# Transformer layer with sparse attention, retention and top-four expert feed-forward

A Trainium2 kernel in Tile, and a series of changes to it. Each change is traced through the code, then its result is given.

The kernel projects a modulated input, runs indexed sparse attention and a decayed retention branch, and combines both through an output projection. A router then picks four of 32 experts per token, and a fully unrolled loop gathers tokens with one-hot matmuls, applies each expert and scatters the results into `acc`. Expert weights stream through buffers of the pool `ring` that `slot()` hands out in a fixed order, while activations, the first layer norm's rows and expert outputs live in the pool `mk`. Tile derives the waits from reads and writes and gives a slot of a tag to a tile at its first write. A runtime `tc.If` runs `overflow` for tokens beyond an expert's 64 places, and a hand-ordered tail handles the last expert, the final normalisation and the stores.

## The inputs

The reference program's inputs, by name, type and shape:

~~~text
x: float32 [1, 256, 1024]
c: float32 [1, 1024]
rel_bias: float32 [32, 8]
w_ada: float32 [1, 1024, 6144]
b_ada: float32 [1, 6144]
w_in: float32 [1, 1024, 3140]
ret_norm_g: float32 [1, 512]
w_out: float32 [1, 1024, 1024]
ln1_g: float32 [1, 1024]
ln1_b: float32 [1, 1024]
w_router: float32 [1, 1024, 32]
b_router: float32 [1, 32]
w_gate_up: float32 [1, 32, 1024, 2048]
b_gate_up: float32 [1, 32, 2048]
w_down: float32 [1, 32, 1024, 1024]
b_down: float32 [1, 32, 1024]
ln2_g: float32 [1, 1024]
ln2_b: float32 [1, 1024]
~~~

## The kernel

This version passes the check below.

~~~python
import math
from contextlib import ExitStack
import numpy as np
import concourse.bass as bass
import concourse.tile as tile
from concourse import mybir
F32 = mybir.dt.float32
F32R = mybir.dt.float32r
I32 = mybir.dt.int32
AF = mybir.ActivationFunctionType
OP = mybir.AluOpType
AX = mybir.AxisListType
SEQ, D, H = 256, 1024, 8
E, FF, CAP = 32, 1024, 64
NEG, PICKED, PAD = -1.0e30, -3.0e38, 3.0e38
ALPHA = 2.0 ** 0.25
EPS = 1e-5
RING = 6
MODS = 2
SPLIT = 192
ROUNDS = 19
def constants():
    f = np.float32
    i = np.arange(128)
    ident = np.eye(128, dtype=f)
    flip = ident[::-1].copy()
    below = (i[:, None] < i[None, :]).astype(f)
    acausal = np.where(i[None, :] > i[:, None], f(NEG), f(0))
    inv = (f(1.0) / (f(10000.0) ** (np.arange(0, 128, 2, dtype=f) / f(128)))).astype(f)
    ang = (np.arange(SEQ, dtype=f)[:, None] * inv[None, :]).astype(f).T
    cos = np.concatenate([np.cos(ang), np.cos(ang)]).astype(f)
    sin = np.concatenate([np.sin(ang), -np.sin(ang)]).astype(f)
    cst = np.concatenate([ident, flip, below, acausal, cos, sin], 1)
    u = 255 - np.arange(384)
    n = np.maximum(u, 0)
    nf = np.maximum(n, 1).astype(f)
    large = 16 + (np.log(nf / f(16)) / f(math.log(8.0)) * f(16)).astype(np.int32)
    bucket = np.where(n < 16, n, np.minimum(large, 31))
    hot = np.zeros((33, 384), f)
    hot[bucket, np.arange(384)] = 1
    hot[:, u < 0] = 0
    hot[32, u < 0] = 1
    lg = np.log(1.0 - 2.0 ** (-5.0 - np.arange(4)))
    dec = np.zeros((1, 4 * 384))
    for h in range(4):
        dec[0, h * 384:h * 384 + 256] = np.exp(lg[h] * np.arange(256)) * 128 ** -0.5
        dec[0, h * 384 + 256:(h + 1) * 384] = np.exp(-lg[h] * i)
    return {"cst": cst.astype(f), "hot": hot, "dec": dec.astype(f)}
def layer(ctx, tc, t, out):
    nc = tc.nc
    V, A, G, T = nc.vector, nc.scalar, nc.gpsimd, nc.tensor
    keep = ctx.enter_context(tc.tile_pool(name="keep", bufs=1))
    ring = ctx.enter_context(tc.tile_pool(name="ring", bufs=RING))
    psum = ctx.enter_context(tc.tile_pool(name="psum", bufs=2, space=bass.MemoryType.PSUM))
    dram = ctx.enter_context(tc.tile_pool(name="dram", bufs=1, space=bass.MemoryType.DRAM))
    pre = ExitStack()
    wk = pre.enter_context(tc.tile_pool(name="wk", bufs=1))
    def ps(tag, shape=(128, 512), name=None):
        return psum.tile(list(shape), F32, name=name or "ps_" + tag, tag=tag, bufs=4 if tag == "g" else 2)
    def mm(o, l, r, start=True, stop=True):
        T.matmul(o, l, r, start=start, stop=stop)
    def sb(name, *shape, pool=None, dt=F32, bufs=1, tag=None):
        return (pool or wk).tile(list(shape), dt, name=name, tag=tag or name, bufs=bufs)
    load = nc.sync.dma_start
    small = A.dma_start
    def spare(name, i, dt=F32):
        return ring.tile([128, 2048], dt, name=name, tag=f"x{i}", bufs=1)
    def rtile():
        return ring.tile([128, 2048], F32, name="w", tag="w", bufs=RING)
    scr7 = spare("scr7", 7).rearrange("p (i c) -> p i c", i=4)
    scr8, scr9, scr10 = spare("scr8", 8), spare("scr9", 9), spare("scr10", 10)
    scr6 = spare("scr6", 6)
    ident = sb("ident", 128, 128, pool=keep)
    small(out=ident, in_=t["cst"][:, 0:128])
    c8 = sb("c8", 8, 128)
    small(out=c8, in_=t["c"].rearrange("o (k p) -> (o k) p", p=128))
    rel = sb("rel", 33, H)
    V.memset(rel[32:33], NEG)
    small(out=rel[0:32], in_=t["rel_bias"])
    hot = scr7[0:33, 0, 0:384]
    small(out=hot, in_=t["hot"])
    ones = sb("ones", 128, 128, pool=keep)
    G.memset(ones, 1.0)
    slots = sb("slots", 128, CAP, pool=keep)
    G.iota(slots, pattern=[[1, CAP]], base=1, channel_multiplier=0, allow_small_or_imprecise_dtypes=True)
    epsc = sb("epsc", 128, 1, pool=keep)
    G.memset(epsc, EPS)
    sg = sb("sg", 8, 128)
    A.activation(sg, c8, AF.Silu)
    pc = ps("t")
    T.transpose(pc[:, 0:8], sg, ident[0:8, 0:8])
    cT = sb("cT", 128, 8, 32)
    V.tensor_copy(cT, pc[:, 0:8, None].to_broadcast([128, 8, 32]))
    mods, b_ada = {}, {}
    def mod_bias(part):
        b_ada[part] = sb("b_ada", 128, 512)
        G.memset(b_ada[part], 0.0)
        small(out=b_ada[part][0:128:32], in_=t["b_ada"][0, part * 2048:(part + 1) * 2048].rearrange("(a b) -> a b", b=512))
    def mod_step(part, k):
        if k == 0:
            mods[part] = ps("s", name="pm")
        pm = mods[part]
        w = rtile()
        load(out=w, in_=t["w_ada"][0, k * 128:(k + 1) * 128, part * 2048:(part + 1) * 2048])
        for j in range(4):
            mm(pm[32 * j:32 * j + 32], cT[:, k], w[:, j * 512:(j + 1) * 512], k == 0, k == 7)
    def mod_row(part):
        row = sb("modrow", 128, 512, pool=keep)
        V.tensor_add(row, mods[part], b_ada[part])
        return row
    def mod_cols(row, lo, n):
        pt = ps("t", (128, 4, 128), name="pmt")
        for b in range(4):
            T.transpose(pt[:, b], row[:, b * 128:(b + 1) * 128], ident)
        col = sb(f"mc{lo}{n}", 128, n, 4, bufs=2)
        V.tensor_copy(col, pt.rearrange("p b (j q) -> p j b q", q=32)[:, lo:lo + n, :, 0])
        return col
    def bcast_row(dst, row, j, add):
        pb = ps("t", name="pb")
        mm(pb, ident[:, 32 * j:32 * j + 1].to_broadcast([128, 128]), row)
        V.tensor_scalar(dst, pb, add, None, op0=OP.add)
    mod_bias(0)
    pf = ps("t")
    mm(pf[0:8, 0:384], rel, hot)
    f8 = scr7[0:8, 1, 0:384]
    V.tensor_copy(f8, pf[0:8, 0:384])
    fd = dram.tile([8, 384], F32, name="fd")
    nc.gpsimd.dma_start(out=fd, in_=f8)
    hank = sb("hank", 128, H, 256, tag="k8a")
    fap = fd[:]
    nc.gpsimd.dma_start(out=hank, in_=bass.AP(tensor=fap.tensor, offset=fap.offset, ap=[[1, 128], [384, H], [1, 256]]))
    dec = scr9[0:1, 0:1536]
    small(out=dec, in_=t["dec"])
    decay = scr8[:, 0:1024].rearrange("p (h c) -> p h c", h=4)
    for h in range(4):
        pd = ps("t", name="pd")
        mm(pd[:, 0:256], dec[:, h * 384 + 256:(h + 1) * 384], dec[:, h * 384:h * 384 + 256])
        A.activation(decay[:, h], pd[:, 0:256], AF.Copy)
    G.affine_select(decay[:, :, 0:128], decay[:, :, 0:128], pattern=[[0, 4], [1, 128]], base=0,
                    channel_multiplier=-1, compare_op=OP.is_ge, fill=0.0)
    ret_g = scr7[0:1, 2]
    small(out=ret_g, in_=t["ret_norm_g"])
    retg = scr9[:, 1536:2048]
    pb = ps("t")
    mm(pb, ones[0:1, :], ret_g)
    A.activation(retg, pb, AF.Copy)
    ln8 = sb("ln8", 16, 128)
    small(out=ln8[0:8], in_=t["ln1_g"].rearrange("o (k p) -> (o k) p", p=128))
    small(out=ln8[8:16], in_=t["ln1_b"].rearrange("o (k p) -> (o k) p", p=128))
    lnc = sb("lnc", 128, 16)
    pb = ps("t")
    T.transpose(pb[:, 0:16], ln8, ident[0:16, 0:16])
    A.activation(lnc, pb[:, 0:16], AF.Copy)
    cst = sb("cst", 128, 896)
    small(out=cst, in_=t["cst"][:, 128:1024])
    flip, below, acausal = cst[:, 0:128], cst[:, 128:256], cst[:, 256:384]
    cos, sin = cst[:, 384:640], cst[:, 640:896]
    xn = []
    for k in range(8):
        mod_step(0, k)
        if k in (3, 4):
            xs = sb(f"x{k - 3}", 128, D)
            load(out=xs, in_=t["x"][0, (k - 3) * 128:(k - 2) * 128, :])
            xn.append(xs)
    xT = []
    for b in range(8):
        if b % 2 == 0:
            xT.append(ps("g", (128, 2, 256), name="xT"))
        for s in range(2):
            T.transpose(xT[b // 2][:, b % 2, s * 128:(s + 1) * 128], xn[s][:, b * 128:(b + 1) * 128], ident)
    bias = sb("bias", 128, H, 256, pool=keep, tag="nn")
    for h in range(0, H, 2):
        pb = ps("t", (128, 2, 256), name="pbias")
        mm(pb, flip, hank[:, h:h + 2])
        A.activation(bias[:, h:h + 2], pb, AF.Copy)
    row = mod_row(0)
    ca = mod_cols(row, 0, 4)
    sha = ca[:, 0:2].rearrange("p a b -> p (a b)")
    sc1 = sb("sc1", 128, 8)
    V.tensor_scalar(sc1, ca[:, 2:4].rearrange("p a b -> p (a b)"), 1.0, None, op0=OP.add)
    hh = spare("hh", 0, F32R).rearrange("p (k t) -> p k t", k=8)
    hl = spare("hl", 1, F32R).rearrange("p (k t) -> p k t", k=8)
    for b in range(8):
        src = xT[b // 2][:, b % 2]
        if b % 2 == 0:
            f2 = sb("hfull", 128, 2, 256, bufs=2, tag="zT")
        f = f2[:, b % 2]
        A.activation(f, src, AF.Identity, bias=sha[:, b:b + 1], scale=sc1[:, b:b + 1])
        V.tensor_copy(hh[:, b], f)
        V.tensor_sub(hl[:, b], f, hh[:, b].bitcast(F32))
    queue = [(p, k) for p in (1, 2) for k in range(8)]
    def mod_next(n=1):
        for p, k in queue[:n]:
            mod_step(p, k)
        del queue[:n]
    nsplit = [0]
    def split(w, views):
        i = nsplit[0]
        nsplit[0] += 1
        hi = spare("whi", 2 + 2 * (i % 2), F32R)
        lo = spare("wlo", 3 + 2 * (i % 2), F32R)
        for src, dst in views:
            A.activation(dst(hi), src, AF.Copy)
            (G if i % 4 == 3 and i < 13 else V).tensor_tensor(dst(lo), src, dst(hi).bitcast(F32), op=OP.subtract)
        return hi, lo
    def w_in(c0, n):
        w = rtile()
        wv = w[:, 0:8 * n].rearrange("p (k c) -> p k c", k=8)
        load(out=wv, in_=t["w_in"][0, :, c0:c0 + n].rearrange("(k p) c -> p k c", p=128))
        hi, lo = split(w, [(w[:, 0:8 * n], lambda d: d[:, 0:8 * n])])
        return [d[:, 0:8 * n].rearrange("p (k c) -> p k c", k=8) for d in (hi, lo)]
    def w_in_q(r):
        w = rtile()
        wv = w.rearrange("p (k g c) -> p k g c", k=8, g=2)
        for g in range(2):
            load(out=wv[:, :, g], in_=t["w_in"][0, :, 256 * g + 64 * r:256 * g + 64 * r + 128]
                 .rearrange("(k p) c -> p k c", p=128))
        hi, lo = split(w, [(wv[:, :, :, 64 * b:64 * b + 64],
                            lambda d, b=b: d.rearrange("p (b k g c) -> p b k g c", b=2, k=8, g=2)[:, b])
                           for b in range(2)])
        return [d.rearrange("p (b k c) -> p b k c", b=2, k=8) for d in (hi, lo)]
    def proj_t(po, w, c0, m):
        hi, lo = w
        for k in range(8):
            mm(po, hi[:, k, c0:c0 + m], hh[:, k], k == 0, False)
            mm(po, hi[:, k, c0:c0 + m], hl[:, k], False, False)
        for k in range(8):
            mm(po, lo[:, k, c0:c0 + m], hh[:, k], False, k == 7)
    def proj_n(po, w, s):
        hi, lo = w
        ss = slice(s * 128, (s + 1) * 128)
        for k in range(8):
            mm(po, hh[:, k, ss], hi[:, k], k == 0, False)
            mm(po, hl[:, k, ss], hi[:, k], False, False)
        for k in range(8):
            mm(po, hh[:, k, ss], lo[:, k], False, k == 7)
    w = w_in(1024, 68)
    pk = ps("g")
    proj_t(pk[0:68, 0:256], w, 0, 68)
    w = w_in(768, 256)
    idx = scr6[:, 0:1024].rearrange("p (i c) -> p i c", i=4)
    kiT = idx[:, 2]
    V.tensor_copy(kiT[0:64], pk[0:64, 0:256])
    V.tensor_copy(kiT[64:128], pk[0:64, 0:256])
    wiT = idx[0:4, 3]
    A.activation(wiT, pk[64:68, 0:256], AF.Copy)
    pq = ps("g", (128, 2, 256), name="pq")
    for b in range(2):
        proj_t(pq[:, b], w, b * 128, 128)
    qiT = idx[:, 0:2]
    A.activation(qiT, pq, AF.Copy)
    pw = ps("t")
    for s in range(2):
        T.transpose(pw[:, 4 * s:4 * s + 4], wiT[:, s * 128:(s + 1) * 128], ident[0:4, 0:4])
    wi = sb("wi", 128, 8)
    V.tensor_scalar(wi, pw[:, 0:8], 0.0625, None, op0=OP.mult)
    score = []
    for s in range(2):
        n = 128 * (s + 1)
        rel_s = []
        for half in range(2):
            p_ = ps("g", (128, 2, 256), name="psc")
            for b in range(2):
                mm(p_[:, b, 0:n], qiT[half * 64:half * 64 + 64, b, s * 128:(s + 1) * 128],
                   kiT[half * 64:half * 64 + 64, 0:n])
            r = scr7[:, 2 * s + half].rearrange("p (b c) -> p b c", b=2)
            A.activation(r[:, :, 0:n], p_[:, :, 0:n], AF.Relu)
            rel_s.append(r)
        sc = sb(f"score{s}", 128, n)
        if s:
            G.memset(sc[:, 0:128], 0.0)
        G.tensor_copy(sc[:, n - 128:n], acausal)
        for h in range(4):
            V.scalar_tensor_tensor(sc, rel_s[h % 2][:, h // 2, 0:n], wi[:, 4 * s + h:4 * s + h + 1], sc,
                                   op0=OP.mult, op1=OP.add)
        score.append(sc)
        for r in range(8):
            best = sb("best", 128, 8, bufs=2)
            V.max(best, sc)
            V.match_replace(sc, best, sc, PICKED)
        V.tensor_scalar(sc, sc, PICKED, NEG, op0=OP.not_equal, op1=OP.mult)
    qaT = sb("qaT", 128, 4, 256, tag="k4a")
    for r in range(0, 4, 2):
        hi, lo = w_in_q(r)
        pq = ps("g", (128, 2, 256), name="pq")
        for b in range(2):
            proj_t(pq[:, b], (hi[:, b], lo[:, b]), 0, 128)
        A.activation(qaT[:, r:r + 2], pq, AF.Copy)
    mod_next()
    w = w_in(512, 256)
    pk = ps("g", (128, 2, 256), name="pk")
    for b in range(2):
        proj_t(pk[:, b], w, 128 * b, 128)
    kva = scr8[:, 1024:1536].rearrange("p (b c) -> p b c", b=2)
    A.activation(kva, pk, AF.Copy)
    kaT = kva[:, 0]
    pv = ps("t", name="pv")
    for s in range(2):
        T.transpose(pv[:, s * 128:(s + 1) * 128], kva[:, 1, s * 128:(s + 1) * 128], ident)
    va = sb("va", 128, 2, 128)
    A.activation(va, pv[:, 0:256].rearrange("p (s c) -> p s c", s=2), AF.Copy)
    rot = sb("rot", 128, 2, 4, 256, tag="k8c")
    def rotary(dst, c0, m):
        for b2 in range(2):
            mod_next(MODS)
            w = w_in(c0 + 256 * b2, 256)
            pr = ps("g", (128, 2, 256), name="pr")
            for b in range(2):
                proj_t(pr[:, b], w, b * 128, 128)
            a = scr8[:, 1536:2048].rearrange("p (b c) -> p b c", b=2)
            V.tensor_mul(a, pr, cos[:, None, :].to_broadcast([128, 2, 256]))
            o = dst[:, 2 * b2:2 * b2 + 2]
            V.tensor_mul(o[0:64], pr[64:128], sin[64:128, None, :].to_broadcast([64, 2, 256]))
            V.tensor_mul(o[64:128], pr[0:64], sin[0:64, None, :].to_broadcast([64, 2, 256]))
            G.tensor_add(o, o, a)
        return dst
    pt_ = [m[:, 0:1536].rearrange("p (r c) -> p r c", r=4) for m in (scr9, scr10)]
    def softmax(s, r):
        n = 128 * (s + 1)
        for g in range(2):
            hs = slice(64 * g, 64 * g + 64)
            h = 4 * g + r
            bm = scr7[:, g].rearrange("p (b c) -> p b c", b=2)
            G.tensor_add(bm[:, :, 0:n], bias[:, h:h + 2, 256 - n:256], score[s][:, None, :].to_broadcast([128, 2, n]))
            pl = ps("g", (128, 2, 256), name="pl")
            for b in range(2):
                mm(pl[:, b, 0:n], qaT[hs, r + b, s * 128:(s + 1) * 128], kaT[hs, 0:n])
            lg = scr7[:, 2 + g].rearrange("p (b c) -> p b c", b=2)
            V.scalar_tensor_tensor(lg[:, :, 0:n], pl[:, :, 0:n], 0.125, bm[:, :, 0:n], op0=OP.mult, op1=OP.add)
            mx = sb("mx", 128, 2, bufs=2)
            V.tensor_reduce(mx, lg[:, :, 0:n], axis=AX.X, op=OP.max, negate=True)
            sm = sb("sm", 128, 2, bufs=2)
            for b in range(2):
                A.activation(lg[:, b, 0:n], lg[:, b, 0:n], AF.Exp, bias=mx[:, b:b + 1], scale=1.0,
                             accum_out=sm[:, b:b + 1])
            V.reciprocal(sm, sm)
            for b in range(2):
                V.tensor_scalar(lg[:, b, 0:n], lg[:, b, 0:n], sm[:, b:b + 1], None, op0=OP.mult)
            pp = ps("t", (128, 2, 256), name="pp")
            for b in range(2):
                for k in range(s + 1):
                    T.transpose(pp[:, b, k * 128:(k + 1) * 128], lg[:, b, k * 128:(k + 1) * 128], ident)
            c0 = 0 if s == 0 else 128
            A.activation(pt_[g][:, r:r + 2, c0:c0 + n], pp[:, :, 0:n], AF.Copy)
    qrT = rotary(rot[:, 0], 1092, 0)
    softmax(0, 0)
    softmax(0, 2)
    krT = rotary(rot[:, 1], 1604, 2)
    softmax(1, 0)
    softmax(1, 2)
    vr = scr6[:, 0:1024].rearrange("p (s c) -> p s c", s=2)
    gr = scr6[:, 1024:2048].rearrange("p (s c) -> p s c", s=2)
    for b in range(2):
        mod_next(MODS)
        w = w_in(2116 + 256 * b, 256)
        pv = ps("g", (128, 2, 256), name="pv")
        for s in range(2):
            proj_n(pv[:, s], w, s)
        A.activation(vr[:, :, 256 * b:256 * b + 256], pv, AF.Copy)
    for b in range(2):
        mod_next(MODS)
        w = w_in(2628 + 256 * b, 256)
        pv = ps("g", (128, 2, 256), name="pv")
        for s in range(2):
            proj_n(pv[:, s], w, s)
        A.activation(gr[:, :, 256 * b:256 * b + 256], pv, AF.Silu)
    for s in range(2):
        G.tensor_mul(gr[:, s], gr[:, s], retg)
    ch = sb("ch", 128, 8, 256, tag="k8a", dt=F32R)
    pos = []
    for r in range(0, 4, 2):
        po = ps("g", (128, 2, 256), name="po")
        for b in range(2):
            for g in range(2):
                o = po[64 * g:64 * g + 64, b]
                mm(o, va[:, 0, 64 * g:64 * g + 64], pt_[g][:, r + b, 0:256], True, False)
                mm(o[:, 128:256], va[:, 1, 64 * g:64 * g + 64], pt_[g][:, r + b, 256:384], False, True)
        pos.append(po)
    at = scr9[:, 0:1536].rearrange("p (h c) -> p h c", h=4)
    for h in range(0, 4, 2):
        pa = ps("g", (128, 2, 256), name="pa")
        for b in range(2):
            mm(pa[:, b], krT[:, h + b, 0:128], qrT[:, h + b])
        V.tensor_mul(at[:, h:h + 2, 0:256], pa, decay[:, h:h + 2])
    pa = ps("g", (128, 4, 128), name="pa")
    for h in range(4):
        mm(pa[:, h], krT[:, h, 128:256], qrT[:, h, 128:256])
    V.tensor_mul(at[:, :, 256:384], pa, decay[:, :, 0:128])
    cl = sb("cl", 128, 8, 256, dt=F32R, tag="k8c")
    def cat(k, src):
        A.activation(ch[:, k:k + 2], src, AF.Copy)
        V.tensor_sub(cl[:, k:k + 2], src, ch[:, k:k + 2].bitcast(F32))
    for i in range(2):
        cat(2 * i, pos[i])
    rn = scr10[:, 0:1024].rearrange("p (s c) -> p s c", s=2)
    for s in range(2):
        po = ps("g", (128, 4, 128), name="po")
        for h in range(4):
            mm(po[:, h], at[:, h, s * 128:(s + 1) * 128], vr[:, 0, h * 128:(h + 1) * 128], True, s == 0)
            if s:
                mm(po[:, h], at[:, h, 256:384], vr[:, 1, h * 128:(h + 1) * 128], False, True)
        st = sb("st", 128, 4, 6, bufs=2)
        mv = sb("mv", 128, 4, 2, bufs=2)
        for h in range(4):
            V.bn_stats(st[:, h], po[:, h])
            V.bn_aggr(mv[:, h], st[:, h])
        sd = sb("sd", 128, 4, bufs=2)
        A.activation(sd, mv[:, :, 1], AF.Sqrt, bias=epsc)
        V.reciprocal(sd, sd)
        for h in range(4):
            V.tensor_scalar(rn[:, s, h * 128:(h + 1) * 128], po[:, h], mv[:, h, 0:1], sd[:, h:h + 1],
                            op0=OP.subtract, op1=OP.mult)
        V.tensor_mul(rn[:, s], rn[:, s], gr[:, s])
    nn = sb("nn", 128, 2, D, pool=keep, tag="nn")
    mod_bias(1)
    rowb = mod_row(1)
    mod_bias(2)
    cb = mod_cols(rowb, 2, 2)
    ga = sb("ga", 128, D, tag="k4a")
    for j in range(2):
        bcast_row(ga[:, j * 512:(j + 1) * 512], rowb, j, 1.0)
    mod_next(16)
    w_rt = sb("w_rt", 128, 8, E)
    small(out=w_rt, in_=t["w_router"][0].rearrange("(k p) e -> p k e", p=128))
    b_rt = sb("b_rt", 1, E)
    small(out=b_rt, in_=t["b_router"])
    wo = []
    for r in range(0, 4, 2):
        w = rtile()
        wv = w.rearrange("p (b c) -> p b c", b=2)
        for g in range(2):
            load(out=wv[64 * g:64 * g + 64],
                 in_=t["w_out"][0, 256 * g + 64 * r:256 * g + 64 * (r + 2), :].rearrange("(b p) c -> p b c", p=64))
        wo.append(w)
    for h in range(0, 4, 2):
        w = rtile()
        load(out=w.rearrange("p (b c) -> p b c", b=2), in_=t["w_out"][0, 512 + 128 * h:512 + 128 * (h + 2), :]
             .rearrange("(b p) c -> p b c", p=128))
        wo.append(w)
    b_gu = sb("b_gu", 128, 512, pool=keep)
    small(out=b_gu, in_=t["b_gate_up"][0].rearrange("e (a b) -> (e a) b", b=512))
    rows_ = sb("rows_", 128, 512, pool=keep)
    b_dn = rows_[0:64]
    small(out=b_dn, in_=t["b_down"][0].rearrange("e (a b) -> (e a) b", b=512))
    for i, n in enumerate(("ln1_g", "ln1_b", "ln2_g", "ln2_b")):
        small(out=rows_[64 + 2 * i:66 + 2 * i], in_=t[n].rearrange("o (a b) -> (o a) b", b=512))
    rowc = mod_row(2)
    cc = mod_cols(rowc, 0, 2)
    ha = sb("ha", 128, 8, pool=keep)
    hb = sb("hb", 128, 8, pool=keep)
    tmp8 = sb("tmp8", 128, 8)
    V.tensor_scalar(tmp8, cc.rearrange("p a b -> p (a b)"), 1.0, None, op0=OP.add)
    V.tensor_mul(ha, tmp8, lnc[:, 0:8])
    V.tensor_mul(hb, tmp8, lnc[:, 8:16])
    V.tensor_add(hb, hb, cb.rearrange("p a b -> p (a b)"))
    w_ha = sb("w_ha", 128, 8, E)
    V.tensor_tensor(w_ha, w_rt, ha[:, :, None].to_broadcast([128, 8, E]), op=OP.mult)
    def out_proj(ks, s, j):
        ss, js = slice(s * 128, (s + 1) * 128), slice(j * 512, (j + 1) * 512)
        for k in ks:
            hi, lo = [d.rearrange("p (b c) -> p b c", b=2)[:, k % 2, js] for d in wos[k // 2]]
            mm(pz[s][j], ch[:, k, ss], hi, k == 0, False)
            mm(pz[s][j], cl[:, k, ss], hi, False, False)
            mm(pz[s][j], ch[:, k, ss], lo, False, k == 7)
    def out_all(k2):
        for s in range(2):
            for j in range(2):
                out_proj((2 * k2, 2 * k2 + 1), s, j)
    def split_wo(k2):
        wos.append(split(wo[k2], [(wo[k2], lambda d: d)]))
    pz = [[ps("g", name="pz") for _ in range(2)] for _ in range(2)]
    wos = []
    split_wo(0)
    split_wo(1)
    out_all(0)
    for h in (0, 2):
        pp = ps("t", (128, 2, 256), name="pp")
        for b in range(2):
            for s in range(2):
                T.transpose(pp[:, b, s * 128:(s + 1) * 128], rn[:, s, (h + b) * 128:(h + b + 1) * 128], ident)
        cat(4 + h, pp)
    split_wo(2)
    out_all(1)
    split_wo(3)
    out_all(2)
    part = sb("part", 128, 2, E)
    V.tensor_reduce(part[:, 0], w_ha.rearrange("p k e -> p e k"), axis=AX.X, op=OP.add)
    w_hb = sb("w_hb", 128, 8, E)
    V.tensor_tensor(w_hb, w_rt, hb[:, :, None].to_broadcast([128, 8, E]), op=OP.mult)
    V.tensor_reduce(part[:, 1], w_hb.rearrange("p k e -> p e k"), axis=AX.X, op=OP.add)
    pw = ps("s", (128, 2, 256), name="pw")
    mm(pw[:, 0, 0:E], ones, part[:, 0])
    mm(pw[:, 1, 0:E], ones, part[:, 1], True, False)
    mm(pw[:, 1, 0:E], ones[0:1, :], b_rt, False, True)
    sums = sb("sums", 128, 2, E)
    A.activation(sums, pw[:, :, 0:E], AF.Copy)
    lgt = sb("lgt", 128, 2, 36, pool=keep)
    G.memset(lgt[:, :, 0:4], PAD)
    top = sb("top", 128, 2, 8, pool=keep)
    rest = sb("rest", 128, 2, 36, pool=keep)
    msk = sb("msk", 128, 2, E, pool=keep)
    for s in range(2):
        st = sb("lst", 128, 2, 6, bufs=2)
        pr = ps("s")
        z = nn[:, s]
        for j in range(2):
            js = slice(j * 512, (j + 1) * 512)
            out_proj((6, 7), s, j)
            V.tensor_mul(z[:, js], pz[s][j], ga[:, js])
            V.scalar_tensor_tensor(z[:, js], xn[s][:, js], ALPHA, z[:, js], op0=OP.mult, op1=OP.add)
            pn = ps("t", (128, 4, 128), name="pn")
            for b in range(4):
                T.transpose(pn[:, b], z[:, j * 512 + b * 128:j * 512 + (b + 1) * 128], ident)
            zT = sb("zT", 128, 4, 128, bufs=2)
            A.activation(zT, pn, AF.Copy)
            V.bn_stats(st[:, j], z[:, js])
            for b in range(4):
                k = 4 * j + b
                mm(pr[:, 0:E], zT[:, b], w_ha[:, k], k == 0, k == 7)
        mv = sb("lmv", 128, 2, bufs=2)
        V.bn_aggr(mv, st)
        sd = sb("lsd", 128, 2, bufs=2)
        A.activation(sd[:, 0:1], mv[:, 1:2], AF.Sqrt, bias=epsc)
        V.reciprocal(sd[:, 0:1], sd[:, 0:1])
        V.tensor_scalar(sd[:, 1:2], mv[:, 0:1], -1.0, None, op0=OP.mult)
        lraw = sb("lraw", 128, E, bufs=2)
        V.scalar_tensor_tensor(lraw, sums[:, 0], sd[:, 1:2], pr[:, 0:E], op0=OP.mult, op1=OP.add)
        V.scalar_tensor_tensor(lgt[:, s, 4:36], lraw, sd[:, 0:1], sums[:, 1], op0=OP.mult, op1=OP.add)
        V.max(top[:, s], lgt[:, s])
        V.match_replace(rest[:, s], top[:, s], lgt[:, s], PICKED)
        V.tensor_scalar(msk[:, s], rest[:, s, 4:36], PICKED, None, op0=OP.is_equal)
        V.tensor_mul(sd[:, 1:2], sd[:, 0:1], sd[:, 1:2])
        A.activation(z, z, AF.Identity, bias=sd[:, 1:2], scale=sd[:, 0:1])
    prk = ps("s", (128, 2, 256), name="prk")
    mm(prk[:, 0, 0:E], below, msk[:, 0])
    mm(prk[:, 1, 0:E], ones, msk[:, 0], True, False)
    mm(prk[:, 1, 0:E], below, msk[:, 1], False, True)
    rk = sb("rk", 128, 2, E, pool=keep)
    V.scalar_tensor_tensor(rk, prk[:, :, 0:E], 1.0, msk, op0=OP.add, op1=OP.mult)
    gate = sb("gate", 128, 2, E, pool=keep)
    def finish_routing():
        nv0 = sb("nv0", 128, 2, pool=keep)
        den = sb("den", 128, 2, pool=keep)
        V.tensor_scalar(nv0, top[:, :, 4], -1.0, None, op0=OP.mult)
        for s in range(2):
            A.activation(gate[:, s], lgt[:, s, 4:36], AF.Exp, bias=nv0[:, s:s + 1], scale=1.0)
            V.scalar_tensor_tensor(gate[:, s], gate[:, s], 1.0, msk[:, s], op0=OP.mult, op1=OP.mult,
                                   accum_out=den[:, s:s + 1])
        V.reciprocal(den, den)
        for s in range(2):
            V.tensor_scalar(gate[:, s], gate[:, s], den[:, s:s + 1], None, op0=OP.mult)
        V.scalar_tensor_tensor(late, rk, float(CAP) + 0.5, gate, op0=OP.is_gt, op1=OP.mult)
        nc.gpsimd.dma_start(out=late_d.rearrange("(s p) e -> p s e", p=128), in_=late)
        most = sb("most", 128, 1, pool=keep)
        V.tensor_reduce(most, rk, axis=AX.XY, op=OP.max)
        pm = ps("s")
        T.transpose(pm[0:1, 0:128], most, ident)
        V.tensor_reduce(most[0:1], pm[0:1, 0:128], axis=AX.X, op=OP.max)
        V.tensor_scalar(over, most[0:1], float(CAP) + 0.5, None, op0=OP.is_gt)
    late = sb("late", 128, 2, E, pool=keep)
    late_d = dram.tile([256, E], F32, name="late_d")
    over = sb("over", 1, 1, pool=keep, dt=I32)
    gf = sb("gf", 128, D, pool=keep)
    pre.close()
    mk = ctx.enter_context(tc.tile_pool(name="mk", bufs=2))
    acc = mk.tile([128, 2, D], F32, name="acc", bufs=1)
    def half_row(r, i, j, scale):
        pb = ps("s", name="pb")
        mm(pb, ident[64:72, 64 + 2 * i + j:65 + 2 * i + j].to_broadcast([8, 128]), rows_[64:72])
        A.activation(r[:, j * 512:(j + 1) * 512], pb, AF.Copy, scale=scale)
    def residual():
        g = mk.tile([128, D], F32, name="ln1g", tag="y")
        b = mk.tile([128, D], F32, name="ln1b", tag="ylast", bufs=1)
        for j in range(2):
            half_row(g, 0, j, ALPHA)
            half_row(b, 1, j, ALPHA)
        for s in range(2):
            G.tensor_mul(acc[:, s], nn[:, s], g)
            G.tensor_add(acc[:, s], acc[:, s], b)
    nslot = [0]
    def slot():
        i = nslot[0]
        nslot[0] += 1
        order = ("w", "w", 0, 1, 8, 7, "w", "w", 9, 6, 10, "w", "w", 2, 3, 4, 5)
        if i < ROUNDS * len(order):
            x = order[i % len(order)]
        else:
            x = [x for x in order if x != 10][(i - ROUNDS * len(order)) % (len(order) - 1)]
        return rtile() if x == "w" else spare("w", x)
    def load_up(e):
        ws = []
        for k in range(8):
            w = slot()
            load(out=w, in_=t["w_gate_up"][0, e, k * 128:(k + 1) * 128, :])
            ws.append(w)
        return ws
    def load_down(e):
        ws = []
        for i in range(4):
            w = slot().rearrange("p (j c) -> p j c", j=2)
            load(out=w, in_=down_rows(e, i))
            ws.append(w)
        return ws
    def load_down_last(e):
        ws = [slot().rearrange("p (j c) -> p j c", j=2) for _ in range(4)]
        for c in range(2):
            cs = slice(c * 512, (c + 1) * 512)
            for i in range(4):
                for js in ((slice(0, 1), slice(1, 2)) if c == 1 and i == 3 else (slice(0, 2),)):
                    load(out=ws[i][:, js, cs], in_=down_rows(e, i)[:, js, cs])
        return ws
    def down_rows(e, i):
        return t["w_down"][0, e, i * 256:(i + 1) * 256, :].rearrange("(p j) c -> p j c", j=2)
    def dispatch(pair):
        e = 2 * pair
        oh = mk.tile([128, 2, 2, CAP], F32, name="oh")
        for s in range(2):
            V.tensor_tensor(oh[:, s], slots[:, None, :].to_broadcast([128, 2, CAP]),
                            rk[:, s, e:e + 2, None].to_broadcast([128, 2, CAP]), op=OP.is_equal)
        xe = mk.tile([128, 8, 128], F32, name="xe")
        for b4 in range(0, 8, 4):
            pg = ps("t", (128, 4, 128), name="pg")
            for b in range(4):
                i = b4 + b
                for s in range(2):
                    mm(pg[:, b], nn[:, s, i * 128:(i + 1) * 128], oh[:, s].rearrange("p e c -> p (e c)"),
                       s == 0, s == 1)
            for b in range(4):
                i = b4 + b
                if b % 2 == 0:
                    V.tensor_scalar(xe[:, i], pg[:, b], ha[:, i:i + 1], hb[:, i:i + 1], op0=OP.mult, op1=OP.add)
                else:
                    A.activation(xe[:, i], pg[:, b], AF.Identity, bias=hb[:, i:i + 1], scale=ha[:, i:i + 1])
        return xe, oh
    def weigh(pair, oh):
        e = 2 * pair
        for s in range(2):
            V.tensor_tensor(oh[:, s], oh[:, s], gate[:, s, e:e + 2, None].to_broadcast([128, 2, CAP]), op=OP.mult)
        po = ps("t", name="pohT")
        for s in range(2):
            T.transpose(po[:, s * 128:(s + 1) * 128], oh[:, s].rearrange("p e c -> p (e c)"), ident)
        ohT = mk.tile([128, 256], F32, name="ohT")
        A.activation(ohT, po[:, 0:256], AF.Copy)
        return ohT
    def swiglu(act, pg, pu):
        g = mk.tile([128, 512], F32, name="sw_g")
        s = mk.tile([128, 512], F32, name="sw_s", bufs=1)
        u = mk.tile([128, 512], F32, name="sw_u")
        V.tensor_scalar(g, pg, 7.0, None, op0=OP.min)
        A.activation(s, g, AF.Sigmoid, scale=1.702)
        V.tensor_scalar(u, pu, 7.0, -7.0, op0=OP.min, op1=OP.max)
        V.tensor_mul(g, g, s)
        act = u if act is None else act
        V.scalar_tensor_tensor(act, u, 1.0, g, op0=OP.add, op1=OP.mult)
        return act
    def up(e, xe, ws):
        pg, pu = ps("g", name="pgate"), ps("g", name="pup")
        x0 = (e % 2) * CAP
        for q, p_ in ((0, pg), (2, pu)):
            for c in range(2):
                r = 4 * e + q + c
                mm(p_[64 * c:64 * c + 64], ident[:, r:r + 1].to_broadcast([128, CAP]), b_gu, True, False)
        for k in range(8):
            w = ws[k]
            for q, p_ in ((0, pg), (2, pu)):
                for c in range(2):
                    mm(p_[64 * c:64 * c + 64], xe[:, k, x0:x0 + CAP], w[:, (q + c) * 512:(q + c + 1) * 512],
                       False, k == 7)
        act = mk.tile([128, 512], F32, name="act")
        swiglu(act, pg, pu)
        return act
    def act_t(act, aT):
        pa = ps("t", (128, 4, 128), name="pact")
        for i in range(2):
            for j in range(2):
                T.transpose(pa[:, 2 * i + j], act[:, 256 * i + j:256 * i + j + 255:2], ident)
        A.activation(aT, pa, AF.Copy)
        return aT
    def down_bias(py, e):
        for c in range(2):
            r = 2 * e + c
            mm(py[64 * c:64 * c + 64], ident[0:64, r:r + 1].to_broadcast([64, CAP]), b_dn, True, False)
    def down_part(py, aT, w, i):
        for j in range(2):
            a = aT[:, 2 * (i % 2) + j, 64 * (i // 2):64 * (i // 2) + 64]
            for c in range(2):
                mm(py[64 * c:64 * c + 64], a, w[:, j, c * 512:(c + 1) * 512], False, i == 3 and j == 1)
    def down_out(py, e, y):
        o = (e % 2) * CAP
        for c in range(2):
            V.tensor_mul(y[o:o + CAP, c], py[64 * c:64 * c + 64], gf[64 * c:64 * c + 64, c * 512:(c + 1) * 512])
    def down(e, act, y, ws):
        aT = act_t(act, mk.tile([128, 4, 128], F32, name="aT"))
        py = ps("s", name="py")
        down_bias(py, e)
        for i in range(4):
            down_part(py, aT, ws[i], i)
        down_out(py, e, y)
    def scatter(y, ohT):
        for s in range(2):
            for c in range(2):
                p_ = ps("s", name="psc")
                mm(p_, ohT[:, s * 128:(s + 1) * 128], y[:, c])
                o = acc[:, s, c * 512:(c + 1) * 512]
                V.tensor_add(o, o, p_)
    def overflow():
        with tc.For_i(0, E) as e:
            bgd = rows_[96:102]
            nc.sync.dma_start(out=bgd[0:4], in_=t["b_gate_up"][0, bass.ds(e, 1), :].rearrange("e (a b) -> (e a) b", b=512))
            nc.sync.dma_start(out=bgd[4:6], in_=t["b_down"][0, bass.ds(e, 1), :].rearrange("e (a b) -> (e a) b", b=512))
            gc = mk.tile([128, 2], F32, name="ov_gc", bufs=1)
            nc.sync.dma_start(out=gc, in_=late_d.rearrange("(s p) e -> p s e", p=128)[:, :, bass.ds(e, 1)]
                              .rearrange("p s e -> p (s e)"))
            for s in range(2):
                h2T = mk.tile([128, 8, 128], F32, name="h2T", tag="y")
                wt = mk.tile([128, 2, 512], F32, name="ov_w", tag="y")
                for b4 in range(0, 8, 4):
                    pn = ps("t", (128, 4, 128), name="pn")
                    for b in range(4):
                        i = b4 + b
                        T.transpose(pn[:, b], nn[:, s, i * 128:(i + 1) * 128], ident)
                        V.tensor_scalar(h2T[:, i], pn[:, b], ha[:, i:i + 1], hb[:, i:i + 1], op0=OP.mult, op1=OP.add)
                p4 = [ps("g", name="ov_p") for _ in range(4)]
                for k in range(8):
                    for q in range(4):
                        w = wt[:, q % 2]
                        nc.sync.dma_start(out=w, in_=t["w_gate_up"][0, bass.ds(e, 1), k * 128:(k + 1) * 128,
                                                                    q * 512:(q + 1) * 512].rearrange("e p c -> p (e c)"))
                        mm(p4[q], h2T[:, k], w, k == 0, False)
                for q in range(4):
                    mm(p4[q], ident[96:102, 96 + q:97 + q].to_broadcast([6, 128]), bgd, False, True)
                acts = [swiglu(None, p4[c], p4[2 + c]) for c in range(2)]
                for c in range(2):
                    act_t(acts[c], acts[c].rearrange("p (i c) -> p i c", i=4))
                py = [ps("s", name="py") for _ in range(2)]
                for i in range(4):
                    for j in range(2):
                        a = acts[i // 2][:, 128 * (2 * (i % 2) + j):128 * (2 * (i % 2) + j) + 128]
                        for c in range(2):
                            w = wt[:, c]
                            nc.sync.dma_start(out=w, in_=t["w_down"][0, bass.ds(e, 1), i * 256:(i + 1) * 256,
                                                                     c * 512:(c + 1) * 512]
                                              .rearrange("e (p j) c -> p (e j) c", j=2)[:, j])
                            mm(py[c], a, w, i == 0 and j == 0, False)
                for c in range(2):
                    mm(py[c], ident[96:102, 100 + c:101 + c].to_broadcast([6, 128]), bgd, False, True)
                    tm = mk.tile([128, 512], F32, name="sw_g")
                    V.tensor_mul(tm, py[c], gf[:, c * 512:(c + 1) * 512])
                    o = acc[:, s, c * 512:(c + 1) * 512]
                    V.scalar_tensor_tensor(o, tm, gc[:, s:s + 1], o, op0=OP.mult, op1=OP.add)
    xe, oh = dispatch(0)
    for j in range(2):
        bcast_row(gf[:, j * 512:(j + 1) * 512], rowc, 2 + j, 1.0)
    finish_routing()
    ohT = weigh(0, oh)
    acts, ys = {}, {}
    for e in range(E - 1):
        if e == E - 4:
            ln2 = spare("ln2", 10).rearrange("p (i c) -> p i c", i=2)
            g2, b2 = ln2[:, 0], ln2[:, 1]
            for i in range(4):
                half_row(ln2[:, i // 2], 2 + i // 2, i % 2, 1.0)
        wu = load_up(e)
        wd = load_down(e - 1) if e else None
        if e % 2 == 0:
            y = mk.tile([128, 2, 512], F32, name="y", **({"tag": "ylast", "bufs": 1} if e == E - 2 else {}))
        acts[e] = up(e, xe, wu), y, ohT
        if e == 0:
            residual()
        if e % 2 == 1:
            xe, oh = dispatch(e // 2 + 1)
            ohT = weigh(e // 2 + 1, oh)
        if e:
            a, yp, op = acts.pop(e - 1)
            down(e - 1, a, yp, wd)
            if e % 2 == 0:
                scatter(yp, op)
    wu = load_up(E - 1)
    wd = load_down(E - 2)
    wl = load_down_last(E - 1)
    act, y, ohT = acts.pop(E - 2)
    r = nc.values_load(over[0:1, 0:1], min_val=0, max_val=1)
    with tc.If(r > 0):
        overflow()
    ctx.enter_context(tc.manual_schedule())
    st = [mk.tile([128, 2, 6], F32, name="fst") for _ in range(2)]
    mv = mk.tile([128, 2, 2], F32, name="fmv")
    sd = mk.tile([128, 2, 2], F32, name="fsd")
    qs = [slice(64 * q, 64 * q + 64) for q in range(2)]
    halves = [slice(0, 512), slice(512, 1024)]
    def quarter(c, q):
        return slice(c * 512 + q * 256, c * 512 + q * 256 + 256)
    def last_bias(c):
        py = ps("s", name="py")
        row = 2 * (E - 1) + c
        for q in range(2):
            mm(py[qs[q], 0:256], ident[0:64, row:row + 1].to_broadcast([64, CAP]), b_dn[:, quarter(0, q)], True, False)
        return py
    def last_part(c, i):
        for j in range(2):
            for q in range(2):
                mm(pl[c][qs[q], 0:256], aT[1][:, 2 * (i % 2) + j, 64 * (i // 2):64 * (i // 2) + 64],
                   wl[i][:, j, quarter(c, q)], False, i == 3 and j == 1)
    def last_out(c):
        for q in range(2):
            V.tensor_mul(y[CAP:, c, quarter(0, q)], pl[c][qs[q], 0:256], gf[qs[q], quarter(c, q)])
    p1 = [None, None]
    def x1(s, c):
        return p1[s] if c else acc[:, s, halves[0]]
    def x1_acc(s):
        p1[s] = ps("g", name="p1")
        mm(p1[s], ident, acc[:, s, halves[1]], True, False)
    def x1_scatter(s, c):
        if c:
            mm(p1[s], ohT[:, s * 128:(s + 1) * 128], y[:, 1], False, True)
        else:
            p0 = ps("g", name="p0")
            mm(p0, ohT[:, s * 128:(s + 1) * 128], y[:, 0])
            V.tensor_add(x1(s, 0), x1(s, 0), p0)
        V.bn_stats(st[s][:, c], x1(s, c))
    def norm(s, c, lo=0, hi=512):
        o, cs = acc[:, s, c * 512 + lo:c * 512 + hi], slice(c * 512 + lo, c * 512 + hi)
        V.scalar_tensor_tensor(o, x1(s, c)[:, lo:hi], mv[:, s, 0:1], g2[:, cs], op0=OP.subtract, op1=OP.mult)
        V.scalar_tensor_tensor(o, o, sd[:, s, 0:1], b2[:, cs], op0=OP.mult, op1=OP.add)
    def norm_pool(s, c, lo=0, hi=512):
        o, cs = acc[:, s, c * 512 + lo:c * 512 + hi], slice(c * 512 + lo, c * 512 + hi)
        A.activation(o, x1(s, c)[:, lo:hi], AF.Identity, bias=sd[:, s, 1:2], scale=sd[:, s, 0:1])
        G.tensor_mul(o, o, g2[:, cs])
        G.tensor_add(o, o, b2[:, cs])
    def spread(s):
        V.reciprocal(sd[:, s, 0:1], sd[:, s, 0:1])
        V.scalar_tensor_tensor(sd[:, s, 1:2], mv[:, s, 0:1], -1.0, sd[:, s, 0:1], op0=OP.mult, op1=OP.mult)
    def store(s, c, queue):
        queue.dma_start(out=out[0, s * 128:(s + 1) * 128, halves[c]], in_=acc[:, s, halves[c]])
    aT = [mk.tile([128, 4, 128], F32, name="aT") for _ in range(2)]
    act_t(act, aT[0])
    act = up(E - 1, xe, wu)
    py = ps("s", name="py")
    down_bias(py, E - 2)
    for i in range(4):
        down_part(py, aT[0], wd[i], i)
        if i == 0:
            act_t(act, aT[1])
        elif i < 3:
            x1_acc(i - 1)
    down_out(py, E - 2, y)
    pl = [last_bias(0)]
    for i in range(4):
        last_part(0, i)
        if i == 2:
            pl.append(last_bias(1))
    last_out(0)
    last_part(1, 0)
    for s in range(2):
        x1_scatter(s, 0)
        last_part(1, 1 + s)
    last_part(1, 3)
    last_out(1)
    x1_scatter(0, 1)
    V.bn_aggr(mv[:, 0], st[0])
    A.activation(sd[:, 0, 0:1], mv[:, 0, 1:2], AF.Sqrt, bias=epsc)
    x1_scatter(1, 1)
    spread(0)
    norm_pool(0, 0)
    V.bn_aggr(mv[:, 1], st[1])
    A.activation(sd[:, 1, 0:1], mv[:, 1, 1:2], AF.Sqrt, bias=epsc)
    norm(0, 1)
    store(0, 1, nc.sync)
    spread(1)
    norm_pool(1, 0, 0, SPLIT)
    norm(1, 1)
    store(0, 0, nc.scalar)
    store(1, 1, nc.sync)
    norm(1, 0, SPLIT)
    store(1, 0, nc.scalar)
_INS = ["x", "c", "rel_bias", "w_ada", "b_ada", "w_in", "ret_norm_g", "w_out", "ln1_g", "ln1_b", "w_router",
        "b_router", "w_gate_up", "b_gate_up", "w_down", "b_down", "ln2_g", "ln2_b"]
def kernel(**inputs):
    import concourse.bacc as bacc
    from concourse.bass_utils import run_bass_kernel_spmd
    nc = bacc.Bacc("TRN2", target_bir_lowering=False, num_devices=1)
    arrays = {f"in_{n}": np.ascontiguousarray(inputs[n]) for n in _INS}
    arrays.update({f"in_{n}": a for n, a in constants().items()})
    aps = {n[3:]: nc.dram_tensor(n, a.shape, mybir.dt.from_np(a.dtype), kind="ExternalInput").ap()
           for n, a in arrays.items()}
    out = nc.dram_tensor("out_0", (1, SEQ, D), F32, kind="ExternalOutput").ap()
    with tile.TileContext(nc) as tc:
        with ExitStack() as ctx:
            layer(ctx, tc, aps, out)
    r = run_bass_kernel_spmd(nc, [arrays], core_ids=[0])
    return r.results[0]["out_0"]
~~~

## The check

Each version is built for the chip and then run in the instruction-level simulator with its race detector on. The run must end, and the outputs must be finite and agree with the reference within bounds. A version can fail by a data race (a PSUM bank conflict among them), a semaphore race, a deadlock, NaN or inf, wrong values, a read of memory that it has not written, or a refusal by the build. The simulator fills memory that was never written with NaN and refuses most reads of bytes that still belong to an earlier tile. Tile gives a tile its slot at its first write; tiles of one tag take their slots in the order in which the code first writes them, while other ready work may be reordered; a deadlock over slots is found when the kernel is built.

## Change 1, to the kernel above

~~~diff
--- before.py
+++ after.py
@@ -12,10 +12,12 @@
 AX = mybir.AxisListType
 SEQ, D, H = 256, 1024, 8
 E, FF, CAP = 32, 1024, 64
+LIMIT = CAP
 NEG, PICKED, PAD = -1.0e30, -3.0e38, 3.0e38
 ALPHA = 2.0 ** 0.25
 EPS = 1e-5
 RING = 6
+DBG = None
 MODS = 2
 SPLIT = 192
 ROUNDS = 19
@@ -55,6 +57,9 @@
     dram = ctx.enter_context(tc.tile_pool(name="dram", bufs=1, space=bass.MemoryType.DRAM))
     pre = ExitStack()
     wk = pre.enter_context(tc.tile_pool(name="wk", bufs=1))
+    def dbg(name, ap):
+        if DBG is not None and name in DBG:
+            nc.gpsimd.dma_start(out=DBG[name], in_=ap)
     def ps(tag, shape=(128, 512), name=None):
         return psum.tile(list(shape), F32, name=name or "ps_" + tag, tag=tag, bufs=4 if tag == "g" else 2)
     def mm(o, l, r, start=True, stop=True):
@@ -83,6 +88,8 @@
     G.memset(ones, 1.0)
     slots = sb("slots", 128, CAP, pool=keep)
     G.iota(slots, pattern=[[1, CAP]], base=1, channel_multiplier=0, allow_small_or_imprecise_dtypes=True)
+    if LIMIT < CAP:
+        G.memset(slots[:, LIMIT:], -1.0)
     epsc = sb("epsc", 128, 1, pool=keep)
     G.memset(epsc, EPS)
     sg = sb("sg", 8, 128)
@@ -531,6 +538,7 @@
         V.tensor_scalar(msk[:, s], rest[:, s, 4:36], PICKED, None, op0=OP.is_equal)
         V.tensor_mul(sd[:, 1:2], sd[:, 0:1], sd[:, 1:2])
         A.activation(z, z, AF.Identity, bias=sd[:, 1:2], scale=sd[:, 0:1])
+    dbg("nn", nn)
     prk = ps("s", (128, 2, 256), name="prk")
     mm(prk[:, 0, 0:E], below, msk[:, 0])
     mm(prk[:, 1, 0:E], ones, msk[:, 0], True, False)
@@ -549,14 +557,14 @@
         V.reciprocal(den, den)
         for s in range(2):
             V.tensor_scalar(gate[:, s], gate[:, s], den[:, s:s + 1], None, op0=OP.mult)
-        V.scalar_tensor_tensor(late, rk, float(CAP) + 0.5, gate, op0=OP.is_gt, op1=OP.mult)
+        V.scalar_tensor_tensor(late, rk, float(LIMIT) + 0.5, gate, op0=OP.is_gt, op1=OP.mult)
         nc.gpsimd.dma_start(out=late_d.rearrange("(s p) e -> p s e", p=128), in_=late)
         most = sb("most", 128, 1, pool=keep)
         V.tensor_reduce(most, rk, axis=AX.XY, op=OP.max)
         pm = ps("s")
         T.transpose(pm[0:1, 0:128], most, ident)
         V.tensor_reduce(most[0:1], pm[0:1, 0:128], axis=AX.X, op=OP.max)
-        V.tensor_scalar(over, most[0:1], float(CAP) + 0.5, None, op0=OP.is_gt)
+        V.tensor_scalar(over, most[0:1], float(LIMIT) + 0.5, None, op0=OP.is_gt)
     late = sb("late", 128, 2, E, pool=keep)
     late_d = dram.tile([256, E], F32, name="late_d")
     over = sb("over", 1, 1, pool=keep, dt=I32)
@@ -568,12 +576,13 @@
         pb = ps("s", name="pb")
         mm(pb, ident[64:72, 64 + 2 * i + j:65 + 2 * i + j].to_broadcast([8, 128]), rows_[64:72])
         A.activation(r[:, j * 512:(j + 1) * 512], pb, AF.Copy, scale=scale)
+    def rows(i, scale):
+        r = mk.tile([128, D], F32, name="lnrow", tag="y", bufs=3)
+        for j in range(2):
+            half_row(r, i, j, scale)
+        return r
     def residual():
-        g = mk.tile([128, D], F32, name="ln1g", tag="y")
-        b = mk.tile([128, D], F32, name="ln1b", tag="ylast", bufs=1)
-        for j in range(2):
-            half_row(g, 0, j, ALPHA)
-            half_row(b, 1, j, ALPHA)
+        g, b = rows(0, ALPHA), rows(1, ALPHA)
         for s in range(2):
             G.tensor_mul(acc[:, s], nn[:, s], g)
             G.tensor_add(acc[:, s], acc[:, s], b)
@@ -581,7 +590,7 @@
     def slot():
         i = nslot[0]
         nslot[0] += 1
-        order = ("w", "w", 0, 1, 8, 7, "w", "w", 9, 6, 10, "w", "w", 2, 3, 4, 5)
+        order = ("w",) * RING + (0, 1, 8, 7, 9, 6, 10, 2, 3, 4, 5)
         if i < ROUNDS * len(order):
             x = order[i % len(order)]
         else:
@@ -650,9 +659,7 @@
         A.activation(s, g, AF.Sigmoid, scale=1.702)
         V.tensor_scalar(u, pu, 7.0, -7.0, op0=OP.min, op1=OP.max)
         V.tensor_mul(g, g, s)
-        act = u if act is None else act
         V.scalar_tensor_tensor(act, u, 1.0, g, op0=OP.add, op1=OP.mult)
-        return act
     def up(e, xe, ws):
         pg, pu = ps("g", name="pgate"), ps("g", name="pup")
         x0 = (e % 2) * CAP
@@ -712,8 +719,8 @@
             nc.sync.dma_start(out=gc, in_=late_d.rearrange("(s p) e -> p s e", p=128)[:, :, bass.ds(e, 1)]
                               .rearrange("p s e -> p (s e)"))
             for s in range(2):
-                h2T = mk.tile([128, 8, 128], F32, name="h2T", tag="y")
-                wt = mk.tile([128, 2, 512], F32, name="ov_w", tag="y")
+                h2T = mk.tile([128, 8, 128], F32, name="h2T", tag="y", bufs=3)
+                wt = mk.tile([128, 2, 512], F32, name="ov_w", tag="y", bufs=3)
                 for b4 in range(0, 8, 4):
                     pn = ps("t", (128, 4, 128), name="pn")
                     for b in range(4):
@@ -729,9 +736,10 @@
                         mm(p4[q], h2T[:, k], w, k == 0, False)
                 for q in range(4):
                     mm(p4[q], ident[96:102, 96 + q:97 + q].to_broadcast([6, 128]), bgd, False, True)
-                acts = [swiglu(None, p4[c], p4[2 + c]) for c in range(2)]
+                act = mk.tile([128, 2, 512], F32, name="ov_act", tag="y", bufs=3)
                 for c in range(2):
-                    act_t(acts[c], acts[c].rearrange("p (i c) -> p i c", i=4))
+                    swiglu(act[:, c], p4[c], p4[2 + c])
+                    act_t(act[:, c], act[:, c].rearrange("p (i c) -> p i c", i=4))
                 py = [ps("s", name="py") for _ in range(2)]
                 for i in range(4):
                     for j in range(2):
@@ -778,7 +786,7 @@
     wu = load_up(E - 1)
     wd = load_down(E - 2)
     wl = load_down_last(E - 1)
-    act, y, ohT = acts.pop(E - 2)
+    act, _, ohT = acts.pop(E - 2)
     r = nc.values_load(over[0:1, 0:1], min_val=0, max_val=1)
     with tc.If(r > 0):
         overflow()
@@ -832,6 +840,7 @@
         V.scalar_tensor_tensor(sd[:, s, 1:2], mv[:, s, 0:1], -1.0, sd[:, s, 0:1], op0=OP.mult, op1=OP.mult)
     def store(s, c, queue):
         queue.dma_start(out=out[0, s * 128:(s + 1) * 128, halves[c]], in_=acc[:, s, halves[c]])
+    y = mk.tile([128, 2, 512], F32, name="y", bufs=3)
     aT = [mk.tile([128, 4, 128], F32, name="aT") for _ in range(2)]
     act_t(act, aT[0])
     act = up(E - 1, xe, wu)
~~~

This change moves the layer-norm rows, the overflow activations and the final `y` to three-buffer tiles of tag `y`, reorders `slot()`, trims `swiglu` and adds `LIMIT` and `DBG` hooks. Two things are to be checked: whether `acts[i // 2]` in `overflow` names the activations that `act_t` has just transposed, and whether every tile of tag `y`, the loop's included, is requested with a consistent slot count.

After the diff `overflow` assigns a local `act`, the tile `ov_act`, and `act_t(act[:, c], ...)` writes the transposes back into it. Nothing in `overflow` assigns `acts` any more, so `acts[i // 2]` looks up the dictionary that `layer` creates with `acts, ys = {}, {}`. Each iteration after the first pops entry `e - 1`, and `acts.pop(E - 2)` takes the last one before `overflow()` is called. The dictionary is then empty and `acts[0]` has no key. That is a fault, but it is traced only after the expert loop.

The pool `mk` is opened with `bufs=2`. The loop's `y` carries no `bufs` argument for e = 0, 2, ..., 28, so tag `y` is first requested with two slots. At e = 0 that request comes first, then `up`, then `residual()`, which calls `rows(0, ALPHA)`. There `mk.tile([128, D], F32, name="lnrow", tag="y", bufs=3)` asks the same tag of the same pool for three. Tiles of one tag share one set of slots, so the counts contradict each other and the build stops in the first iteration, before it reaches `overflow`.

Verdict: the build refuses it.

Result: the version was refused by the build.

~~~text
AssertionError: In a pool, same tags must have the same bufs, align_bytes and offset, but bufs 3 != 2 or align_bytes 32 != 32 or offset None != None for y
  line 898, in kernel: layer(ctx, tc, aps, out)
  line 777, in layer: residual()
  line 585, in residual: g, b = rows(0, ALPHA), rows(1, ALPHA)
  line 580, in rows: r = mk.tile([128, D], F32, name="lnrow", tag="y", bufs=3)
~~~

## Change 2, to the kernel above

~~~diff
--- before.py
+++ after.py
@@ -12,10 +12,12 @@
 AX = mybir.AxisListType
 SEQ, D, H = 256, 1024, 8
 E, FF, CAP = 32, 1024, 64
+LIMIT = CAP
 NEG, PICKED, PAD = -1.0e30, -3.0e38, 3.0e38
 ALPHA = 2.0 ** 0.25
 EPS = 1e-5
 RING = 6
+DBG = None
 MODS = 2
 SPLIT = 192
 ROUNDS = 19
@@ -55,6 +57,9 @@
     dram = ctx.enter_context(tc.tile_pool(name="dram", bufs=1, space=bass.MemoryType.DRAM))
     pre = ExitStack()
     wk = pre.enter_context(tc.tile_pool(name="wk", bufs=1))
+    def dbg(name, ap):
+        if DBG is not None and name in DBG:
+            nc.gpsimd.dma_start(out=DBG[name], in_=ap)
     def ps(tag, shape=(128, 512), name=None):
         return psum.tile(list(shape), F32, name=name or "ps_" + tag, tag=tag, bufs=4 if tag == "g" else 2)
     def mm(o, l, r, start=True, stop=True):
@@ -83,6 +88,8 @@
     G.memset(ones, 1.0)
     slots = sb("slots", 128, CAP, pool=keep)
     G.iota(slots, pattern=[[1, CAP]], base=1, channel_multiplier=0, allow_small_or_imprecise_dtypes=True)
+    if LIMIT < CAP:
+        G.memset(slots[:, LIMIT:], -1.0)
     epsc = sb("epsc", 128, 1, pool=keep)
     G.memset(epsc, EPS)
     sg = sb("sg", 8, 128)
@@ -531,6 +538,7 @@
         V.tensor_scalar(msk[:, s], rest[:, s, 4:36], PICKED, None, op0=OP.is_equal)
         V.tensor_mul(sd[:, 1:2], sd[:, 0:1], sd[:, 1:2])
         A.activation(z, z, AF.Identity, bias=sd[:, 1:2], scale=sd[:, 0:1])
+    dbg("nn", nn)
     prk = ps("s", (128, 2, 256), name="prk")
     mm(prk[:, 0, 0:E], below, msk[:, 0])
     mm(prk[:, 1, 0:E], ones, msk[:, 0], True, False)
@@ -549,14 +557,14 @@
         V.reciprocal(den, den)
         for s in range(2):
             V.tensor_scalar(gate[:, s], gate[:, s], den[:, s:s + 1], None, op0=OP.mult)
-        V.scalar_tensor_tensor(late, rk, float(CAP) + 0.5, gate, op0=OP.is_gt, op1=OP.mult)
+        V.scalar_tensor_tensor(late, rk, float(LIMIT) + 0.5, gate, op0=OP.is_gt, op1=OP.mult)
         nc.gpsimd.dma_start(out=late_d.rearrange("(s p) e -> p s e", p=128), in_=late)
         most = sb("most", 128, 1, pool=keep)
         V.tensor_reduce(most, rk, axis=AX.XY, op=OP.max)
         pm = ps("s")
         T.transpose(pm[0:1, 0:128], most, ident)
         V.tensor_reduce(most[0:1], pm[0:1, 0:128], axis=AX.X, op=OP.max)
-        V.tensor_scalar(over, most[0:1], float(CAP) + 0.5, None, op0=OP.is_gt)
+        V.tensor_scalar(over, most[0:1], float(LIMIT) + 0.5, None, op0=OP.is_gt)
     late = sb("late", 128, 2, E, pool=keep)
     late_d = dram.tile([256, E], F32, name="late_d")
     over = sb("over", 1, 1, pool=keep, dt=I32)
@@ -568,12 +576,13 @@
         pb = ps("s", name="pb")
         mm(pb, ident[64:72, 64 + 2 * i + j:65 + 2 * i + j].to_broadcast([8, 128]), rows_[64:72])
         A.activation(r[:, j * 512:(j + 1) * 512], pb, AF.Copy, scale=scale)
+    def rows(i, scale):
+        r = mk.tile([128, D], F32, name="lnrow", tag="y", bufs=3)
+        for j in range(2):
+            half_row(r, i, j, scale)
+        return r
     def residual():
-        g = mk.tile([128, D], F32, name="ln1g", tag="y")
-        b = mk.tile([128, D], F32, name="ln1b", tag="ylast", bufs=1)
-        for j in range(2):
-            half_row(g, 0, j, ALPHA)
-            half_row(b, 1, j, ALPHA)
+        g, b = rows(0, ALPHA), rows(1, ALPHA)
         for s in range(2):
             G.tensor_mul(acc[:, s], nn[:, s], g)
             G.tensor_add(acc[:, s], acc[:, s], b)
@@ -712,8 +721,8 @@
             nc.sync.dma_start(out=gc, in_=late_d.rearrange("(s p) e -> p s e", p=128)[:, :, bass.ds(e, 1)]
                               .rearrange("p s e -> p (s e)"))
             for s in range(2):
-                h2T = mk.tile([128, 8, 128], F32, name="h2T", tag="y")
-                wt = mk.tile([128, 2, 512], F32, name="ov_w", tag="y")
+                h2T = mk.tile([128, 8, 128], F32, name="h2T", tag="y", bufs=3)
+                wt = mk.tile([128, 2, 512], F32, name="ov_w", tag="y", bufs=3)
                 for b4 in range(0, 8, 4):
                     pn = ps("t", (128, 4, 128), name="pn")
                     for b in range(4):
@@ -729,13 +738,14 @@
                         mm(p4[q], h2T[:, k], w, k == 0, False)
                 for q in range(4):
                     mm(p4[q], ident[96:102, 96 + q:97 + q].to_broadcast([6, 128]), bgd, False, True)
-                acts = [swiglu(None, p4[c], p4[2 + c]) for c in range(2)]
+                act = mk.tile([128, 2, 512], F32, name="ov_act", tag="y", bufs=3)
                 for c in range(2):
-                    act_t(acts[c], acts[c].rearrange("p (i c) -> p i c", i=4))
+                    swiglu(act[:, c], p4[c], p4[2 + c])
+                    act_t(act[:, c], act[:, c].rearrange("p (i c) -> p i c", i=4))
                 py = [ps("s", name="py") for _ in range(2)]
                 for i in range(4):
                     for j in range(2):
-                        a = acts[i // 2][:, 128 * (2 * (i % 2) + j):128 * (2 * (i % 2) + j) + 128]
+                        a = act[:, i // 2, 128 * (2 * (i % 2) + j):128 * (2 * (i % 2) + j) + 128]
                         for c in range(2):
                             w = wt[:, c]
                             nc.sync.dma_start(out=w, in_=t["w_down"][0, bass.ds(e, 1), i * 256:(i + 1) * 256,
@@ -763,7 +773,7 @@
         wu = load_up(e)
         wd = load_down(e - 1) if e else None
         if e % 2 == 0:
-            y = mk.tile([128, 2, 512], F32, name="y", **({"tag": "ylast", "bufs": 1} if e == E - 2 else {}))
+            y = mk.tile([128, 2, 512], F32, name="y", bufs=3) if e < E - 2 else None
         acts[e] = up(e, xe, wu), y, ohT
         if e == 0:
             residual()
@@ -778,7 +788,7 @@
     wu = load_up(E - 1)
     wd = load_down(E - 2)
     wl = load_down_last(E - 1)
-    act, y, ohT = acts.pop(E - 2)
+    act, _, ohT = acts.pop(E - 2)
     r = nc.values_load(over[0:1, 0:1], min_val=0, max_val=1)
     with tc.If(r > 0):
         overflow()
@@ -832,6 +842,7 @@
         V.scalar_tensor_tensor(sd[:, s, 1:2], mv[:, s, 0:1], -1.0, sd[:, s, 0:1], op0=OP.mult, op1=OP.mult)
     def store(s, c, queue):
         queue.dma_start(out=out[0, s * 128:(s + 1) * 128, halves[c]], in_=acc[:, s, halves[c]])
+    y = mk.tile([128, 2, 512], F32, name="y", bufs=3)
     aT = [mk.tile([128, 4, 128], F32, name="aT") for _ in range(2)]
     act_t(act, aT[0])
     act = up(E - 1, xe, wu)
~~~

This change puts the layer-norm rows, the overflow tiles and every `y` on one three-buffer tag, allocates the last `y` after `overflow`, and adds inactive `LIMIT` and `DBG` hooks. Two things are to be checked: whether no more than three tiles of tag `y` must be live at once, and whether the late `y` is the tile that `down_out`, `last_out` and `x1_scatter` all use for the last pair.

Every request of tag `y` now says `bufs=3`, and each tile is 4096 bytes per partition, so three slots take what two of `y` and one of `ylast` took. First writes run `g`, `b` in `residual()`, then the `y` of e = 0 in `down` at iteration 1. The readers of `g` and `b` are the `G` operations at e = 0. Each loop `y` ends with `scatter` at e + 2, before the next one's first write at e + 3. In `overflow` each `s` needs `h2T`, `wt` and `act`, which is three. The next `h2T` follows the matmuls that read the old one. No circle arises.

The entry of `E - 2` holds `None`, which goes to `_`. The late `y` is assigned before any tail call, and `last_out` and `x1_scatter` look up that same variable. `down_out(py, E - 2, y)` has `o` = 0 and writes rows 0 to 63 of both halves. `last_out(c)` writes rows 64 to 127 of half `c` in two pieces of 256 columns. `x1_scatter(s, c)` reads `y[:, c]` only after both. `LIMIT` equals 64 and `DBG` is `None`, so the hooks issue nothing.

Verdict: it passes the check.

Result: the version passed the check.

## Change 3, on top of change 2

~~~diff
--- before.py
+++ after.py
@@ -590,7 +590,7 @@
     def slot():
         i = nslot[0]
         nslot[0] += 1
-        order = ("w", "w", 0, 1, 8, 7, "w", "w", 9, 6, 10, "w", "w", 2, 3, 4, 5)
+        order = ("w",) * RING + (0, 1, 8, 7, 9, 6, 10, 2, 3, 4, 5)
         if i < ROUNDS * len(order):
             x = order[i % len(order)]
         else:
@@ -659,9 +659,7 @@
         A.activation(s, g, AF.Sigmoid, scale=1.702)
         V.tensor_scalar(u, pu, 7.0, -7.0, op0=OP.min, op1=OP.max)
         V.tensor_mul(g, g, s)
-        act = u if act is None else act
         V.scalar_tensor_tensor(act, u, 1.0, g, op0=OP.add, op1=OP.mult)
-        return act
     def up(e, xe, ws):
         pg, pu = ps("g", name="pgate"), ps("g", name="pup")
         x0 = (e % 2) * CAP
~~~

This change regroups the weight buffers in `slot()` so that the six `w` tiles come first, and removes the `None` case and the return value from `swiglu`. Two things are to be checked: whether each buffer in the new order, `x10` with `ln2` included, is released before its next first write, and whether every caller of `swiglu` passes a destination and ignores the result.

Iteration e from 1 on takes 12 tiles from `slot()`: 8 for `up(e)` and 4 for `down(e - 1)`. The new order has 17 entries, six `w` with six slots and eleven single buffers, so a tile follows the tenant 17 requests back. From request 19 × 17 = 323 on `x10` is left out, and from request 335 on the distance is 16. Both exceed 12, so the former tenant's readers sit in an earlier iteration and need only weights requested earlier. In the first round the former tenants' readers belong to the projections, attention and retention before the expert loop, which need no expert weight. The tail takes requests 368 to 383, whose former tenants, 352 to 367, are read in iterations 29 and 30.

The last `x10` request is 18 × 17 + 12 = 318, `wd[2]` of iteration 26, read by `down(25)`. `ln2` is first written at e = 28, whose requests start at 332, and `x10` is not requested again.

`swiglu` has two callers. `up` passes its tile `act`, and `overflow` passes `act[:, c]`. Neither uses a return value, so the removed lines served no caller.

Verdict: it passes the check.

Result: the version passed the check.
